# A change to a kernel

A Trainium2 kernel in Tile for eight cores. Each change is traced through the code before it is run; then its result is given, and at the end why.

## The inputs

From the reference program:

~~~python
D_MODEL = 1024
BATCH = 1
SEQ = 512
DEPTH = 2
PLE_DIM = 256
GRID_W = 64
EPS = 1e-6
ROPE_THETA = 10000.0
HA = 4
DH_A = 64
DV_A = 2 * DH_A
WIDTH_A = HA * DV_A
QBLK = 128
CB = 512
CONV_W = 31
HC = 8
DC = 64
WIDTH_C = HC * DC
NA_KR = 8
NA_KC = 16
D_FF = int(math.ceil(8 * D_MODEL / 3 / 256) * 256)
COLS = [
    HA * 2 * DH_A,
    HA * 2 * DH_A,
    WIDTH_A,
    2 * CB,
    WIDTH_C,
    WIDTH_C,
    WIDTH_C,
    3 * D_MODEL,
]
SPLITS = list(np.cumsum(COLS)[:-1].tolist())
D_IN = int(sum(COLS))
kernel_name = "hybrid_diffattn_conformer_natten_block"
_drawn_inputs = setup_float32
def setup_float32(seed: int = 0) -> dict:
    key = jax.random.key(0)
    ks = iter(jax.random.split(key, 32))
    L, D = DEPTH, D_MODEL
    def nrm(shape, scale):
        return jax.random.normal(next(ks), shape, jnp.float32) * scale
    def gain(shape):
        return 1.0 + nrm(shape, 0.02)
    return {
        "x": nrm((BATCH, SEQ, D), 1.0),
        "p": nrm((DEPTH, BATCH, SEQ, PLE_DIM), 1.0),
        "norm_mix": gain((L, D)),
        "w_in": nrm((L, D, D_IN), D ** -0.5),
        "lam_q1": nrm((L, DH_A), 0.1),
        "lam_k1": nrm((L, DH_A), 0.1),
        "lam_q2": nrm((L, DH_A), 0.1),
        "lam_k2": nrm((L, DH_A), 0.1),
        "subln_g": gain((L, DV_A)),
        "conv_w": nrm((L, CONV_W, 1, CB), CONV_W ** -0.5),
        "conv_b": nrm((L, CB), 0.02),
        "cln_g": gain((L, CB)),
        "cln_b": nrm((L, CB), 0.02),
        "rpb": nrm((L, HC, 2 * NA_KR - 1, 2 * NA_KC - 1), 0.02),
        "w_br_a": nrm((L, WIDTH_A, D), WIDTH_A ** -0.5),
        "w_br_b": nrm((L, CB, D), CB ** -0.5),
        "w_br_c": nrm((L, WIDTH_C, D), WIDTH_C ** -0.5),
        "w_o": nrm((L, D, D), D ** -0.5),
        "norm_ffn": gain((L, D)),
        "w_ffn_gate": nrm((L, D, D_FF), D ** -0.5),
        "w_ffn_up": nrm((L, D, D_FF), D ** -0.5),
        "w_ffn_down": nrm((L, D_FF, D), D_FF ** -0.5),
        "norm_ple": gain((L, D)),
        "w_ple_in": nrm((L, PLE_DIM, D), PLE_DIM ** -0.5),
        "w_ple_gate": nrm((L, D, D), D ** -0.5),
        "norm_final": gain((D,)),
    }
def setup_float32(seed=0):
    import zlib
    import numpy as np
    out = dict(_drawn_inputs(seed))
    spreads = {}
    factors = {'norm_mix': 2.743,
     'subln_g': 5.781,
     'conv_b': 3.297,
     'cln_g': 5.805,
     'cln_b': 6.187,
     'rpb': 8.0,
     'norm_ffn': 3.454,
     'norm_ple': 8.0,
     'norm_final': 2.804}
    for name, (base, spread) in spreads.items():
        noise = np.random.default_rng([zlib.crc32(name.encode()), seed]).standard_normal(out[name].shape)
        drawn = base * np.exp(spread * noise) if base else spread * noise
        out[name] = __import__('jax').numpy.asarray(drawn.astype(out[name].dtype))
    for name, factor in factors.items():
        out[name] = (out[name] * factor).astype(out[name].dtype)
    return out
def setup_inputs():
    return {k: jnp.asarray(v).astype(jnp.bfloat16) for k, v in setup_float32(0).items()}
~~~

## The kernel

This version passes the check below. Parts that the changes do not touch are left out, as marked.

~~~python
import math
import numpy as np
import ml_dtypes
import concourse.bass as bass
from concourse import mybir
L, S, D, FF = 2, 512, 1024, 2816
F = 352
EPS = 1e-6
CORES = ("core_a", "core_b", "hbm")
BF = mybir.dt.bfloat16
I32 = mybir.dt.int32
F32 = mybir.dt.float32
FR = mybir.dt.float32r
# ... lines 14 to 17 left out
HALF = 256
# ... lines 19 to 72 left out
def kernel(tc, ins, outs):
# ... lines 74 to 83 left out
    def pool(name, bufs, space=None):
        cm = tc.sbuf_pool(name=name, bufs=bufs) if space is None else (
            tc.psum_pool(name=name, bufs=bufs) if space == "psum" else
            tc.tile_pool(name=name, bufs=bufs, space=bass.MemoryType.DRAM))
        pools.append(cm)
# ... lines 89 to 92 left out
    wk = pool("wk", 2)
    ps = pool("ps", 1, "psum")
    dr = pool("dr", 1, "dram")
    def mm(name, shape=None, dt=F32):
        return ps.tile(shape or [128, 512], dt, name=name, tag="mm", bufs=5)
    def tpt(name, shape, dt=BF):
        return ps.tile(shape, dt, name=name, tag="tp", bufs=2)
    def stt(name, shape):
        return ps.tile(shape, F32, name=name, tag="st", bufs=1)
# ... lines 102 to 119 left out
    def load(out, in_):
        d = nc.sync.dma_start(out=out, in_=in_)
        loads.append(d)
# ... lines 123 to 129 left out
    win, wbra, wbc, wo, wg, wu, wd, wpi, wpg = ([None] * L for _ in range(9))
# ... lines 131 to 134 left out
    def load_win(l, names):
        w = ins["w_in"][l]
        win[l] = win[l] or {}
        for nm, c0, off, n in SEGS:
            if nm not in names:
                continue
            pk, o = PACK.get(nm, (nm, 0))
# ... lines 142 to 146 left out
            for a in range(n // 64):
                b = 8 // (n // 64)
                load(out=t[:, a * b:(a + 1) * b, o:o + n], in_=wv[:, a * b:(a + 1) * b, bass.ds(off, n)])
    MIXSEGS = ("k", "q", "a", "g", "qc", "kc", "vc", "v")
    GATESEGS = ("g0", "g1", "g2")
    def load_mid(l):
# ... lines 153 to 157 left out
        wo[l] = wts.tile([128, 8, 128], BF, name=f"wo{l}", tag=f"wo{l}")
        for a in range(2):
            load(out=wo[l][:, 4 * a:4 * a + 4], in_=ins["w_o"][l].rearrange("(k p) c -> p k c", p=128)[:, 4 * a:4 * a + 4])
    def load_ffn(l):
# ... lines 162 to 164 left out
        for a in range(4):
            for b, nm in enumerate(("w_ffn_gate", "w_ffn_up")):
                load(out=wgu[:, b, 2 * a:2 * a + 2], in_=ins[nm][l].rearrange("(k p) c -> p k c", p=128)[:, 2 * a:2 * a + 2])
# ... lines 168 to 182 left out
        load(out=wpi[l][:], in_=ins["w_ple_in"][l].rearrange("(k p) c -> p k c", p=128))
    cfr = cst.tile([128, 384], FR, name="cft")
    load_win(0, ("k",))
    load_x(2, nc.sync)
    load_x(3, nc.sync)
    load_win(0, ("a", "g"))
    identf = cfr[:, 0:128]
    rotf = cfr[:, 128:256]
    onesf = cfr[:, 256:384]
    nc.gpsimd.tensor_copy(identf, ident)
    nc.gpsimd.tensor_copy(rotf, idt[:, 128:256])
    nc.gpsimd.memset(onesf.bitcast(F32), 1.0)
    load_win(0, ("q",))
    load_win(0, ("qc", "kc"))
    tab = cst.tile([128, 2, S], F32, name="tabt")
    for a in range(2):
        nc.sync.dma_start(out=tab[:, a], in_=tab_d[:, a, :])
    cb = cst.tile([128, cb_np.shape[1] - 256], BF, name="cbt")
    nc.sync.dma_start(out=cb[:], in_=cb_d[:, 256:])
    onecol = cb[:, 0:1]
    sel2 = cb[:, 2:4]
    i2 = cb[:, 4:68]
    mask = cb[:, 68:68 + 768].rearrange("p (t r c) -> p t r c", t=3, r=8)
    nc.sync.dma_start(out=rows[8:9, :], in_=ins["norm_mix"][1:2, bass.ds(pid * 128, 128)])
    nc.sync.dma_start(out=rows[9:11, :], in_=ins["norm_ffn"][:, :])
    nc.sync.dma_start(out=rows[11:13, :], in_=ins["norm_ple"][:, :])
    nc.sync.dma_start(out=rows[13:14, :], in_=ins["norm_final"][:].rearrange("(a b) -> a b", a=1))
    nc.sync.dma_start(out=rows[14:16, :], in_=ins["subln_g"][:, :])
    nc.sync.dma_start(out=rows[16:18, 0:64], in_=ins["conv_b"][:, :])
    nc.sync.dma_start(out=rows[18:20, 0:64], in_=ins["cln_g"][:, :])
    nc.sync.dma_start(out=rows[20:22, 0:64], in_=ins["cln_b"][:, :])
    for i, nm in enumerate(("lam_q1", "lam_k1", "lam_q2", "lam_k2")):
        nc.sync.dma_start(out=rows[22 + 2 * i:24 + 2 * i, 0:64], in_=ins[nm][:, :])
    load_win(0, ("vc", "v"))
    cwr = cst.tile([16, L, 128], BF, name="cwr")
    nc.vector.memset(cwr[:], 0.0)
    for l in range(L):
        w = ins["conv_w"][l].rearrange("t a c -> (t a c)")
        g.dma_start(out=cwr[0:15, l, :], in_=w[0:1920].rearrange("(i c) -> i c", c=128))
        g.dma_start(out=cwr[15:16, l, 0:64], in_=w[1920:1984].rearrange("(i c) -> i c", c=64))
    pad = dr.tile([L, 544], BF, name="rpbpad")
    g.dma_start(out=pad[:, :], in_=zero_d[:, :])
    late = [g.dma_start(out=pad[:, 16:16 + 465], in_=ins["rpb"][:, 0].rearrange("l a b -> l (a b)"))]
# ... lines 226 to 232 stand in the diff
    load_mid(0)
    load_p(0)
    mhalf = cst.tile([128, 4], F32, name="mhalf")
    nc.vector.memset(mhalf[:], -0.5)
    def rsqrt_s(v, n, nm, tail=False, add=None, first=None):
        r = wk.tile([128, n], FR, name=f"r_{nm}", tag=f"nwr{n}", bufs=6)
        if add is not None:
            behind(nc.gpsimd.tensor_tensor(out=v, in0=v, in1=add, op=ALU.add), first)
        last = nc.gpsimd.tensor_tensor(out=r[:], in0=v, in1=mhalf[:, 0:n], op=ALU.pow)
        return (r, last) if tail else r
    order = tc.manual_schedule(engines={mybir.EngineType.PE})
    order.__enter__()
    B = {("cs", 0): rcv.tile([128, 8, 8], F32, name="r_cs")}
    for h in range(2):
        B["y", h] = rcv.tile([128, 8, 384], BF, name=f"r_y{h}")
        for st in ("m", "x2", "x4"):
            B[st, h] = rcv.tile([128, 8, HALF], BF, name=f"r_{st}{h}")
        B["x2s", h] = rcv.tile([128, 8, 2], F32, name=f"r_x2s{h}")
    CA, C1, C2_ = (0, 0, 256), (1, 0, 128), (1, 128, 128)
    for c in (CA, C1, C2_):
        h, o, n = c
        for st in ("d", "x3"):
            B[st, h, o] = rcv.tile([128, 8, n], BF, name=f"r_{st}{h}_{o}")
        for st in ("x3s", "x4s"):
            B[st, h, o] = rcv.tile([128, 8, n // 128], F32, name=f"r_{st}{h}_{o}")
    keys = list(B)
    R = {(k[0], l) + k[1:]: B[k] for l in range(L) for k in keys}
    slots = list(R) + [("x4", l, h, o) for l in range(L) for h, o, n in (CA, C1, C2_)]
    semof = {k: i for i, k in enumerate(slots)}
    def after(ins, anchor):
        tc.add_manual_dep(ins.ins, anchor.ins.name, mybir.DependencyInfo(
            mybir.DependencyClass.Sync, mybir.DependencyReason.DATA), reason="not before the data is due")
    def behind(ins, earlier):
        tc.add_manual_dep(ins.ins, earlier.ins.name, mybir.DependencyInfo(
            mybir.DependencyClass.NoSync, mybir.DependencyReason.DATA), reason="issue order")
    zp = cst.tile([128, 544], BF, name="zp")
    nc.vector.memset(zp[:], 0.0)
    def warm(n):
        t = tpt("wm", [128, 512], F32)
        for _ in range(n):
            nc.tensor.matmul(t[:], lhsT=zp[:, 0:128], rhs=zp[:, 0:512], start=True, stop=True)
    warm(6)
    vp = tpt("vp0", [128, 8])
    nc.tensor.transpose(vp[:], rows0[:], ident[0:8, 0:8])
    vec0 = cst.tile([128, 8], F32, name="vec0")
    nc.vector.tensor_copy(vec0[:], vp[:])
    ssl = cst.tile([128, 4], F32, name="ssl")
    hi = wk.tile([128, 8, S], BF, name="hi", tag="big")
    xa = wts.tile([128, 5, S], FR, name="xa", tag="wgu")
    xb = wk.tile([128, 4, S], FR, name="xb", tag="big")
    xf = [xa[:, k, :] if k < 4 else xb[:, k - 4, :] for k in range(8)]
    wf, rs0 = {}, []
    for nm, tags in (("k", ("wo1", "wbc1")), ("q", ("wpg1", "pin"))):
        wf[nm] = [(cst if tg == "pin" else wts).tile([128, 4, 128], FR, name=f"wf_{nm}{i}", tag=tg)
# ... lines 287 to 293 stand in the diff
    dve, act = [], []
    def load_half(h):
        xt[h] = [mm("xt", [128, 4, HALF], BF) for _ in range(2)]
        for ii in range(2):
            i = 2 * h + ii
            jk = wk.tile([128, D], BF, name="jk", tag="dee")
            if ii:
                dve.append(nc.vector.scalar_tensor_tensor(out=jk[:], in0=xrow[:, i, :], scalar=1.0, in1=xrow[:, i, :],
                                                          op0=ALU.mult, op1=ALU.mult, accum_out=ssl[:, i:i + 1]))
            else:
                act.append(nc.scalar.activation(jk[:], xrow[:, i, :], ACTF.Square, accum_out=ssl[:, i:i + 1]))
            for k in range(8):
                nc.tensor.transpose(xt[h][k // 4][:, k % 4, 128 * ii:128 * ii + 128], xrow[:, i, 128 * k:128 * k + 128], ident)
        hc = slice(HALF * h, HALF * h + HALF)
        dve.append(nc.vector.tensor_tensor(out=xa[:, 0:4, hc], in0=xt[h][0][:], in1=vec0[:, 0:4].unsqueeze(2).to_broadcast([128, 4, HALF]),
                                           op=ALU.mult))
        v = ssl[:, 2 * h:2 * h + 2]
        dve.append(nc.vector.tensor_scalar(out=v, in0=v, scalar1=1.0 / D, scalar2=EPS, op0=ALU.mult, op1=ALU.add))
        rs0.append(rsqrt_s(v, 2, "x0"))
        for k in range(4):
            act.append(nc.scalar.activation(xb[:, k, hc], xt[h][1][:, k, :], ACTF.Copy, scale=vec0[:, 4 + k:5 + k]))
        dve.append(nc.vector.tensor_copy(hi[:, 0:4, hc], xa[:, 0:4, hc].bitcast(F32)))
        act.append(nc.scalar.copy(hi[:, 4:8, hc], xb[:, :, hc].bitcast(F32)))
        for q in (dve, act):
            for a_, b_ in zip(q, q[1:]):
                behind(b_, a_)
            del q[:-1]
    load_half(0)
    warm(6)
    def bcast(rs, nm, n=HALF, copy=True):
        bp = stt("bp", [128, n])
        for i in range(n // 128):
            nc.tensor.matmul(bp[:, 128 * i:128 * i + 128], lhsT=rs[:, i:i + 1].to_broadcast([128, 128]),
                             rhs=identf, start=True, stop=True)
        if not copy:
            return bp
        rb = wk.tile([128, n], F32, name="rb_" + nm, tag="rb", bufs=5)
        nc.scalar.copy(rb[:], bp[:])
        return rb
    xres = cst.tile([128, S], F32, name="xres")
    def setup_res():
        xp = tpt("xp", [128, S])
        for i in range(4):
            nc.tensor.transpose(xp[:, 128 * i:128 * i + 128], xrow[:, i, bass.ds(pid * 128, 128)], ident)
        nc.scalar.copy(xres[:], xp[:])
    an = []
    for j in range(4):
# ... lines 341 to 344 left out
        an.append(t)
# ... lines 346 to 351 left out
    def setup_small():
# ... lines 353 to 355 left out
        prod = cst.tile([64, 4], FR, name="prod")
        nc.vector.tensor_tensor(out=prod[:, 0:2], in0=vec[0:64, 22:24], in1=vec[0:64, 24:26], op=ALU.mult)
        nc.vector.tensor_tensor(out=prod[:, 2:4], in0=vec[0:64, 26:28], in1=vec[0:64, 28:30], op=ALU.mult)
# ... lines 359 to 361 left out
        return prod
    def setup_lam(prod):
        lp = stt("lp", [128, 4])
        nc.tensor.matmul(lp[:], lhsT=onesf[0:64, :], rhs=prod[:], start=True, stop=True)
        le = cst.tile([128, 4], F32, name="le")
        nc.scalar.activation(le[:], lp[:], ACTF.Exp)
        nc.vector.tensor_tensor(out=nlam[:], in0=le[:, 2:4], in1=le[:, 0:2], op=ALU.subtract)
        for l in range(L):
            li = 0.8 - 0.6 * math.exp(-0.3 * l)
            nc.vector.tensor_scalar(out=nlam[:, l:l + 1], in0=nlam[:, l:l + 1], scalar1=-li, scalar2=None, op0=ALU.add)
            nc.vector.tensor_scalar(out=subg[:, l:l + 1], in0=vec[:, 14 + l:15 + l], scalar1=(1.0 - li) * math.sqrt(128.0), scalar2=None, op0=ALU.mult)
    cdiag, bm = [None] * L, [None] * L
    def setup_conv(l):
        cp = tpt("cp", [128, 16])
        nc.tensor.transpose(cp[:], cwr[:, l, :], ident[0:16, 0:16])
        cw = cst.tile([128, 16], BF, name=f"cw{l}")
        nc.vector.tensor_scalar(out=cw[:], in0=cp[:], scalar1=0.5, scalar2=None, op0=ALU.mult)
        dg = cst.tile([128, 8, 2, 64], BF, name=f"dg{l}")
        for a in range(2):
            nc.gpsimd.tensor_tensor(out=dg[:, :, a, :], in0=i2.unsqueeze(1).to_broadcast([128, 8, 64]),
                                    in1=cw[:, 8 * a:8 * a + 8].unsqueeze(2).to_broadcast([128, 8, 64]), op=ALU.mult)
        cdiag[l] = dg
    def setup_bias(l):
        bp = mm("bt", [128, 8, 48])
        for r in range(8):
            nc.tensor.matmul(bp[:], lhsT=hot[:, r, :], rhs=shf[:, l, r:r + 8, :], start=(r == 0), stop=(r == 7))
        t = cst.tile([128, 3, 8, 32], BF, name=f"bm{l}")
        for kind, o in enumerate((16, 8, 0)):
            nc.vector.tensor_tensor(out=t[:, kind], in0=bp[:, :, o:o + 32], in1=mask[:, kind], op=ALU.add)
        bm[l] = t
    pin = [None] * L
    def ple_in(l):
        pT = wk.tile([128, 2, S], BF, name="pT", tag="dee")
        for k in range(2):
            tp = mm("ptp", [128, S], BF)
            for i in range(4):
                nc.tensor.transpose(tp[:, 128 * i:128 * i + 128], prow[l][:, i, 128 * k:128 * k + 128], ident)
            nc.scalar.copy(pT[:, k, :], tp[:])
        pp = mm("pp")
        for k in range(2):
            nc.tensor.matmul(pp[:], lhsT=wpi[l][:, k, :], rhs=pT[:, k, :], start=(k == 0), stop=(k == 1))
        t = cst.tile([128, S], F32, name=f"pin{l}", tag="pin")
        nc.scalar.mul(t[:], pp[:], 0.5)
        pin[l] = t
    coll = tc.collective(replica_groups=GROUP, shared_outs=[B[k][:] for k in keys], sems=len(semof))
    cc = coll.__enter__()
    def gather(key, src, pat="R p f -> S p R f", how="repeat", dst=None):
        dst = R[key][:] if dst is None else dst
        sem = cc.sems[semof[key]]
        inc = cc.remote_dma_broadcast_einops(dst, src, remote_sem=sem, **{how: pat})
        cc.wait_inc(sem, inc, acquire=[dst])
    def hs(h):
        return slice(HALF * h, HALF * h + HALF)
# ... lines 415 to 421 stand in the diff
        return slice(HALF * c[0] + c[1], HALF * c[0] + c[1] + c[2])
    hold = []
    def dve_late(ins):
        if hold:
            behind(ins, hold[-1])
            hold.clear()
        return ins
    def send_stats(key, l, c):
        n = c[2]
        sq = wk.tile([128, n], BF, name="sq", tag="sq")
        nc.scalar.activation(sq[:], xres[:, xc(c)], ACTF.Square)
        sp = stt("sp", [128, 2])
        for i in range(n // 128):
            nc.tensor.matmul(sp[:, i:i + 1], lhsT=sq[:, 128 * i:128 * i + 128], rhs=onecol, start=True, stop=True)
        sv = wk.tile([128, 2], F32, name="sv", tag="sv")
        nc.vector.tensor_scalar(out=sv[:, 0:n // 128], in0=sp[:, 0:n // 128], scalar1=EPS / 8, scalar2=None, op0=ALU.add)
        gather((key, l, c[0]) if key == "x2s" else (key, l, c[0], c[1]), sv[:, 0:n // 128])
    def rstd_rows(keys_, anchor=None):
        w = sum(R[k].shape[2] for k in keys_)
        v = wk.tile([128, w], F32, name="vst", tag="vst")
        o = 0
        for k in keys_:
            m = R[k].shape[2]
            red = nc.vector.tensor_reduce(out=v[:, o:o + m], in_=R[k][:].rearrange("p r f -> p f r"), axis=AX.X, op=ALU.add)
            if anchor is not None:
                after(red, anchor)
            o += m
        hold.append(red)
        return rsqrt_s(v[:], w, keys_[0][0])
    class Layer:
        def __init__(self, l):
            self.l = l
            FD = FR
            self.FD = FD
            self.qk = wk.tile([64, 2, S], FR, name="qk", tag="qk", bufs=1)
            self.kr = wk.tile([128, S], FD, name=f"kr{l}", tag="kr", bufs=1)
            self.qr = wk.tile([128, 2, 128], FD, name=f"qr{l}", tag="qr", bufs=1)
            self.vv = wk.tile([128, 4, 192], BF, name="vv", tag="vv", bufs=1)
            if l == 0:
                self.hT = [hi[:, :, hs(h)] for h in range(2)]
            else:
                self.hT = [R["x4", l - 1, h] for h in range(2)]
            self.RB, self.RS = [None] * 2, [None] * 2
            self.tg, self.ys, self.kb, self.qb, self.frs, self.frw, self.zc = ([None] * 2 for _ in range(7))
            self.dd, self.nn, self.pl = {}, {}, {}
        def proj(self, nm, h, sl=None, n=HALF):
            t = mm(nm + "p", [128, n])
            o = HALF * h if self.l == 0 else 0
            cols = bass.ds(par * 128 + o, 128) if sl else slice(o, o + HALF)
            exact = self.l == 0 and nm in wf
            wt = wf[nm] if exact else win[self.l][nm]
# ... lines 473 to 478 left out
        def k(self, h):
            l = self.l
            t = self.proj("k", h)
            if l > 0:
                self.RS[h] = rstd_rows([("x4s", l - 1) + c[:2] for c in (CA, C1, C2_) if c[0] == h], self.first)
# ... lines 484 to 489 left out
        def q(self, h):
            t = self.proj("q", h, True, 128)
            self.qb[h] = qb = wk.tile([128, 128], self.FD, name=f"qb{self.l}", tag="qb")
            nc.vector.scalar_tensor_tensor(out=qb[:], in0=t[:], scalar=0.125, in1=self.RB[h][:, bass.ds(par * 128, 128)],
                                           op0=ALU.mult, op1=ALU.mult)
        def rope(self, kb, n, cosv, sinv, dst):
            rp = mm("ropeps", [128, n])
            nc.tensor.matmul(rp[:], lhsT=rotf, rhs=kb[:], start=True, stop=True)
            t1 = wk.tile([128, n], F32, name="t1", tag="f1", bufs=9)
            nc.vector.tensor_tensor(out=t1[:], in0=kb[:], in1=cosv, op=ALU.mult)
            t2 = wk.tile([128, n], F32, name="t2", tag="f1", bufs=9)
# ... lines 501 to 504 left out
        def qrot(self, h):
            o = bass.ds(par * 128 + HALF * h, 128)
            self.rope(self.qb[h], 128, tab[:, 0, o], tab[:, 1, o], self.qr[:, h, :])
        def ag(self, h):
            t = self.proj("ag", h)
            tn = wk.tile([128, HALF], F32, name="tn", tag="f1", bufs=9)
            nc.vector.tensor_tensor(out=tn[:], in0=t[:], in1=self.RB[h][:], op=ALU.mult)
            sg = wk.tile([64, HALF], F32, name="sg", tag="f1", bufs=9)
# ... lines 513 to 529 left out
        def v(self, h, i):
            t = mm("vp_", [128, 192])
            for k in range(8):
                nc.tensor.matmul(t[:], lhsT=self.hT[h][:, k, 128 * i:128 * i + 128], rhs=win[self.l]["vv"][:, k, :],
                                 start=(k == 0), stop=(k == 7))
            nc.vector.tensor_scalar(out=self.vv[:, 2 * h + i, :], in0=t[:], scalar1=self.RS[h][:, i:i + 1].bitcast(F32), scalar2=None,
                                    op0=ALU.mult)
        def gate(self, h, b):
            if b == 0:
                self.tg[h] = wk.tile([128, 3, HALF], F32, name="tg", tag="tg")
            tg = self.tg[h]
            t = self.proj(f"g{b}", h)
            dve_late(nc.vector.tensor_tensor(out=tg[:, b, :], in0=t[:], in1=self.RB[h][:], op=ALU.mult))
            nc.scalar.activation(tg[:, b, :], tg[:, b, :], ACTF.Tanh, scale=0.5)
        def conv(self):
            l = self.l
            self.z2 = z2 = wk.tile([64, S], F32, name="z2", tag="z2", bufs=1)
            self.zs = zs = wk.tile([128, S], BF, name="zs", tag="zs", bufs=1)
            zv = z2[:].rearrange("p (w r) -> p r w", r=8)
            for b in range(2):
# ... lines 550 to 554 left out
                zh = wk.tile([64, HALF], F32, name="zh", tag="f1", bufs=9)
# ... lines 556 to 560 left out
        def cstat(self):
# ... lines 562 to 564 left out
            sv = wk.tile([128, 2, 4], F32, name="csv", tag="csv", bufs=1)
            nc.vector.tensor_copy(sv[:], sp[:].rearrange("p i a -> p a i"))
            gather(("cs", self.l, 0), sv[:].rearrange("p a b -> p (a b)"))
        def crows(self):
            g = nc.gpsimd
            r = R["cs", self.l, 0]
            self.cyb = cyb = wk.tile([128, 2, 4], FR, name="cyb", tag="cyb", bufs=1)
            s4 = wk.tile([128, 4, 8], F32, name="s4", tag="s4", bufs=1)
# ... lines 573 to 576 left out
            cv = wk.tile([128, 4], F32, name="cv", tag="cv", bufs=1)
# ... lines 578 to 582 left out
        def ctail(self, h):
# ... lines 584 to 590 left out
            zc = wk.tile([64, HALF], F32, name="zc", tag="f1", bufs=9)
# ... lines 592 to 594 left out
        def ctail2(self, h):
            l, zc = self.l, self.zc[h]
            th = wk.tile([64, HALF], F32, name="th", tag="f1", bufs=9)
# ... lines 598 to 605 left out
        def nscore(self, h):
# ... lines 607 to 616 left out
            nm = wk.tile([128, 2], F32, name="nm", tag="nm")
            nc.vector.tensor_reduce(out=nm[:], in_=sp_[:], axis=AX.X, op=ALU.max, negate=True)
            sm = wk.tile([128, 2], F32, name="sm", tag="sm")
            ee = wk.tile([128, 2, 256], BF, name="ee", tag="ee")
            for jj in range(2):
                nc.scalar.activation(ee[:, jj, :], sp_[:, jj, :], ACTF.Exp, bias=nm[:, jj:jj + 1],
# ... lines 623 to 648 left out
        def dscore(self, h):
            sm = wk.tile([128, 2], F32, name="dsm", tag="dsm")
            nm = wk.tile([128, 2], F32, name="dnm", tag="dnm")
            ee = wk.tile([128, 2, 512], BF, name="dee", tag="dee")
            for c in range(2):
                sp_ = mm("dsp")
                nc.tensor.matmul(sp_[:], lhsT=self.qr[64 * c:64 * c + 64, h, :], rhs=self.kr[64 * c:64 * c + 64, :],
                                 start=True, stop=True)
                nc.vector.tensor_reduce(out=nm[:, c:c + 1], in_=sp_[:], axis=AX.X, op=ALU.max, negate=True)
                nc.scalar.activation(ee[:, c, :], sp_[:], ACTF.Exp, bias=nm[:, c:c + 1], accum_out=sm[:, c:c + 1])
            s0 = wk.tile([128, 2], F32, name="ds0", tag="ds0")
            r1 = wk.tile([128, 1], F32, name="dr1", tag="dr1")
            nc.vector.reciprocal(r1[:], sm[:, 1:2])
            nc.vector.scalar_tensor_tensor(out=r1[:], in0=r1[:], scalar=sm[:, 0:1], in1=nlam[:, self.l:self.l + 1],
                                           op0=ALU.mult, op1=ALU.mult)
            dg = wk.tile([128, 128], BF, name="ddg", tag="ddg")
            nc.vector.tensor_scalar(out=dg[:], in0=ident, scalar1=r1[:], scalar2=None, op0=ALU.mult)
            nc.vector.scalar_tensor_tensor(out=s0[:, 0:1], in0=sm[:, 0:1], scalar=128 * EPS, in1=sm[:, 0:1], op0=ALU.mult, op1=ALU.mult)
            self.dd[h] = (ee, dg, s0)
        def dT(self, h):
            ee, dg, s0 = self.dd[h]
            tp = tpt("dtp", [128, 4, 128], F32)
            for a in range(4):
                ks = slice(128 * a, 128 * a + 128)
                nc.tensor.matmul(tp[:, a, :], lhsT=ee[:, 0, ks], rhs=ident, start=True, stop=False)
                i = nc.tensor.matmul(tp[:, a, :], lhsT=ee[:, 1, ks], rhs=dg[:], start=False, stop=True)
            at = wk.tile([128, 4, 128], BF, name="dat", tag="dat")
            nc.scalar.copy(at[:], tp[:])
            self.dd[h] = (at, s0)
            return i
        def dAV(self, h):
            op = mm("dop", [128, 128])
            for a in range(4):
                i = nc.tensor.matmul(op[:], lhsT=self.dd[h][0][:, a, :], rhs=self.vv[:, a, 64:192], start=(a == 0), stop=(a == 3))
            sq = wk.tile([128, 128], BF, name="dsq", tag="dsq")
            vs = wk.tile([128, 1], F32, name="dvs", tag="dvs")
            nc.scalar.activation(sq[:], op[:], ACTF.Square, accum_out=vs[:])
            rd = rsqrt_s(vs[:], 1, "dr", add=self.dd[h][1][:, 0:1], first=self.crow)
            on = wk.tile([128, 128], BF, name="on", tag="on")
            nc.vector.tensor_scalar(out=on[:], in0=op[:], scalar1=rd[:].bitcast(F32), scalar2=None, op0=ALU.mult)
            self.dd[h] = on
            return i
        def dT2(self, h):
            tp2 = tpt("dtp2", [128, 128])
            nc.tensor.transpose(tp2[:], self.dd[h][:], ident)
# ... lines 694 to 700 stand in the diff
                nc.tensor.matmul(pa[:].rearrange("p (e q) -> p e q", e=2), lhsT=wbra[l][:, k, :],
                                 rhs=yr[:, 2 * k:2 * k + 2, 0:128], start=(k == 0), stop=(k == 3))
            pb = mm("pb", [128, HALF])
            for k in range(8):
                nc.tensor.matmul(pb[:], lhsT=wbc[l][0:64, k, :], rhs=yr[0:64, k, 128:384], start=(k == 0), stop=(k == 7))
            if mid:
                mid()
# ... lines 708 to 713 stand in the diff
                sigm(u[:], self.tg[h][:, b, :], pt[:])
                us.append(u)
                if b == 1:
                    nc.vector.tensor_tensor(out=us[0][:], in0=us[0][:], in1=us[1][:], op=ALU.add)
            ms = wk.tile([128, HALF], BF, name="ms", tag="ms")
            nc.vector.tensor_tensor(out=ms[:], in0=us[0][:], in1=us[2][:], op=ALU.add)
            gather(("m", l, h), ms[:])
        def wo(self, h):
            l = self.l
            c = (h, 0, HALF)
            xg0 = self.scaled(c, vec[:, 9 + l:10 + l])
            t = mm("wop", [128, HALF])
            for k in range(8):
                nc.tensor.matmul(t[:], lhsT=wo[l][:, k, :], rhs=R["m", l, h][:, k, :], start=(k == 0), stop=(k == 7))
            self.update("x2", c, t, hv[:, l:l + 1], xg0)
        def scaled(self, c, gvec):
            xg0 = wk.tile([128, c[2]], F32, name="xg0", tag="f1", bufs=9)
# ... lines 731 to 737 stand in the diff
                                                  op0=ALU.mult, op1=ALU.add)
        def gu(self, h, i, mid=None):
            l, hF = self.l, R["x2", self.l, h]
            n = 128 if i < 2 else 96
            if i == 0:
                self.hff = wk.tile([128, 3, HALF], BF, name="hff", tag="hff")
            p2 = mm("pgu", [128, 2, HALF])
            for b, wt in enumerate((wg[l], wu[l])):
                for k in range(8):
                    m = nc.tensor.matmul(p2[0:n, b, :], lhsT=wt[:, k, 128 * i:128 * i + n], rhs=hF[:, k, :],
                                         start=(k == 0), stop=(k == 7))
                    if i == 0 and b == 0 and k == 0:
                        rs = rstd_rows([("x2s", l, h)], m)
                if i == 0 and b == 1:
                    self.frw[h] = rs
                    self.frs[h] = bcast(rs, "x2")
            frs = self.frs[h]
            gg = wk.tile([128, HALF], F32, name="fgg", tag="f1", bufs=9)
            nc.vector.tensor_tensor(out=gg[0:n, :], in0=p2[0:n, 0, :], in1=frs[0:n, :], op=ALU.mult)
            th = wk.tile([128, HALF], F32, name="fth", tag="f1", bufs=9)
            nc.scalar.activation(th[0:n, :], gg[0:n, :], ACTF.Tanh, scale=0.5)
            ahead = mid() if mid else None
            sg = sigm(th[0:n, :], th[0:n, :], gg[0:n, :])
            if ahead:
                behind(sg, ahead)
            nc.vector.tensor_tensor(out=self.hff[0:n, i, :], in0=th[0:n, :], in1=p2[0:n, 1, :], op=ALU.mult)
        def down(self, c, q):
            l, (h, o, n) = self.l, c
            if q == 0:
                self.ds = wk.tile([128, 8, n], BF, name="dsend", tag="big")
            if n == HALF:
                pd = mm("pd", [128, 2, n])
                for e in range(2):
                    m = 2 * q + e
                    for i in range(3):
                        f = 128 if i < 2 else 96
                        nc.tensor.matmul(pd[:, e, :], lhsT=wd[l][0:f, i, 128 * m:128 * m + 128], rhs=self.hff[0:f, i, :],
                                         start=(i == 0), stop=(i == 2))
                if q % 2 == 0:
                    nc.scalar.copy(self.ds[:, 2 * q:2 * q + 2, :], pd[:])
                else:
                    dve_late(nc.vector.tensor_copy(self.ds[:, 2 * q:2 * q + 2, :], pd[:]))
                end = q == 3
            else:
# ... lines 782 to 784 left out
                    nc.tensor.matmul(pd[:], lhsT=self.hff[0:f, i, o:o + n], rhs=wd[l][0:f, i, 512 * q:512 * q + 512],
                                     start=(i == 0), stop=(i == 2))
                rs = self.frw[h][:, o // 128:o // 128 + 1].bitcast(F32)
                if q == 0:
                    nc.scalar.activation(self.ds[:, 0:4, :], pd[:], ACTF.Copy, scale=rs)
                else:
                    ev = dve_late(nc.vector.tensor_scalar(out=self.ds[:, 4:8, :], in0=pd[:], scalar1=rs, scalar2=None, op0=ALU.mult))
                end = q == 1
            if end:
                gather(("d", l, h, o), self.ds[:], "R p S f -> S p R f", "rearrange")
                if n < HALF:
                    return ev
        def x3(self, c):
            l, (h, o, n) = self.l, c
            xg0 = self.scaled(c, vec[:, 11 + l:12 + l])
            t = mm("dsum", [128, n])
            d = R["d", l, h, o]
            if n == HALF:
                for k in range(8):
                    nc.tensor.matmul(t[:], lhsT=ident, rhs=d[:, k, :], start=(k == 0), stop=(k == 7))
                dx = wk.tile([128, n], F32, name="dx", tag="f1", bufs=9)
                nc.vector.tensor_tensor(out=dx[:], in0=t[:], in1=self.frs[h][:], op=ALU.mult)
                return self.update("x3", c, dx, hv[:, 2 + l:3 + l], xg0)
            for k in range(8):
                nc.tensor.matmul(t[:], lhsT=d[:, k, :], rhs=ident, start=(k == 0), stop=(k == 7))
            return self.update("x3", c, t, hv[:, 2 + l:3 + l], xg0)
        def ple_mm(self, c):
            l, (h, o, n) = self.l, c
            pg = mm("pgp", [128, n])
            for k in range(8):
                m = nc.tensor.matmul(pg[:], lhsT=wpg[l][:, k, :], rhs=R["x3", l, h, o][:, k, :], start=(k == 0), stop=(k == 7))
                if k == 0:
                    rs = rstd_rows([("x3s", l, h, o)], m)
            self.pl[c] = pg, rs
        def ple(self, c, mid=None):
            l, (h, o, n) = self.l, c
            pg, rs = self.pl[c]
            gv = vec[:, 8:9] if l + 1 < L else gfin[:]
            xg0 = self.scaled(c, gv)
            rb = bcast(rs, "x3", n)
            th = wk.tile([128, n], F32, name="pth", tag="f1", bufs=9)
            nc.vector.tensor_tensor(out=th[:], in0=pg[:], in1=rb[:], op=ALU.mult)
            nc.scalar.activation(th[:], th[:], ACTF.Tanh, scale=0.5)
            ahead = mid() if mid else None
# ... lines 829 to 843 stand in the diff
            fo = wk.tile([128, m, 128], BF, name="fo", tag="fo")
            nc.vector.tensor_copy(fo[:], tp[:])
            send_stats("x4s", l, c)
            fr = R["x4", l, h][:].rearrange("p k f -> p (k f)")[:, 8 * o:8 * o + 8 * n].rearrange(
                "p (i k c) -> p i k c", i=m, k=8)
            gather(("x4", l, h, o), fo[:], "R p i c -> S p i R c", dst=fr)
        def final2(self, c):
            l, (h, o, n) = self.l, c
            rr = rstd_rows([("x4s", l, h, o)])
            hold.clear()
            ov = outs[0][0].rearrange("(r w) d -> w r d", w=64)
            for i in range(n // 128):
                fr = R["x4", l, h][:].rearrange("p k f -> p (k f)")[:, 8 * o + D * i:8 * o + D * i + D]
                fn = wk.tile([128, D], BF, name="fn", tag="dee")
                b = 32 * h + o // 8 + 16 * i
                if b % 32 == 0:
                    nc.vector.tensor_scalar(out=fn[:], in0=fr, scalar1=rr[:, i:i + 1].bitcast(F32), scalar2=None, op0=ALU.mult)
                else:
                    nc.vector.tensor_scalar(out=fn[:], in0=fr, scalar1=rr[:, i:i + 1].bitcast(F32), scalar2=None, op0=ALU.mult)
                (nc.sync if b % 32 == 0 else nc.scalar).dma_start(out=ov[b:b + 16], in_=fn[:])
    a = Layer(0)
    a.k(0)
    load_half(1)
    a.ag(0)
    a.q(0)
    a.qkc(0)
    a.krot(0)
    a.qrot(0)
    for l in range(L):
        a.k(1)
        if l > 0:
            gate_[0] = a.first
            load_mid(l)
            load_ffn(l)
        a.ag(1)
        a.q(1)
        a.krot(1)
        if l == 0:
            setup_conv(0)
# ... lines 883 to 893 stand in the diff
            a.dscore(0)
            a.qrot(1)
            a.qkc(1)
        a.v(1, 0)
        a.cstat()
        a.dscore(1)
        a.nscore(0)
        a.v(1, 1)
        a.nscore(1)
        if l == 0:
            load_ffn(l)
            load_win(1, MIXSEGS)
            a.gate(0, 0)
# ... lines 907 to 912 stand in the diff
        a.dAV(0)
        a.dT(1)
# ... lines 915 to 922 stand in the diff
        a.ctail(1)
        a.nT(3)
        a.dAV(1)
        a.ctail2(1)
        a.nAV(2)
        a.nAV(3)
        if l == 0:
            a.gate(0, 2)
# ... lines 931 to 943 stand in the diff
            setup_conv(1)
        a.gu(0, 2)
        a.wo(1)
        a.down(CA, 0)
        a.down(CA, 1)
        send_stats("x2s", l, (1, 0, HALF))
        a.down(CA, 2)
        a.down(CA, 3)
        a.gu(1, 0)
        if l + 1 < L:
            a.gu(1, 1, lambda: a.x3(CA))
            a.gu(1, 2)
            send_stats("x3s", l, CA)
            ple_in(0)
            a.down(C1, 0)
            a.down(C1, 1)
            a.ple_mm(CA)
            a.down(C2_, 0)
            a.ple(CA, lambda: a.down(C2_, 1))
            setup_bias(1)
            a.x3(C1)
            send_stats("x4s", l, CA)
            ple_in(1)
            a.x3(C2_)
            send_stats("x3s", l, C1)
            b = Layer(l + 1)
            b.k(0)
            a.ple_mm(C1)
            send_stats("x3s", l, C2_)
            b.ag(0)
            a.ple_mm(C2_)
            b.krot(0)
            b.q(0)
            a.ple(C1)
            b.qrot(0)
            b.qkc(0)
            a.ple(C2_)
            b.v(0, 0)
            send_stats("x4s", l, C1)
            b.v(0, 1)
            b.gate(0, 0)
            send_stats("x4s", l, C2_)
            b.gate(0, 1)
            b.gate(0, 2)
            a = b
        else:
            a.gu(1, 1)
            a.gu(1, 2)
            a.x3(CA)
            a.down(C1, 0)
            a.down(C1, 1)
            send_stats("x3s", l, CA)
            a.down(C2_, 0)
# ... lines 997 to 1014 stand in the diff
    coll.__exit__(None, None, None)
    for cm in reversed(pools):
        cm.__exit__(None, None, None)
~~~

## The check

Each version is built for the chip and then run in the instruction-level simulator with its race detector on. The run must end, and the outputs must be finite and agree with the reference within bounds. A version can fail by a data race, a semaphore race, a deadlock, NaN or inf, wrong values, a read of memory that it has not written, or a refusal by the build. The simulator fills memory that was never written with NaN and refuses most reads of bytes that still belong to an earlier tile. Tile gives a tile its slot at its first write; tiles of one tag take their slots in the order in which the code first writes them, while other ready work may be reordered; a deadlock over slots is found when the kernel is built. The race detector takes semaphore waits and drains, with what follows from them, as order. Queue order serves between TensorE's matmuls and transposes, except in the row-tile case below; on another engine it does not order a compute instruction's write after an earlier compute instruction's read, whatever the distance. It also counts as data races, when nothing orders them, two engines on one PSUM bank and 32-partition quadrant, reads included; two matmuls from different row tiles of one tiling mode into one bank and quadrant; and two Pool instructions in which different Q7 cores both read or both write the same 16 partitions, the cores being counted from each operand's start partition. A wait on an engine's compute instruction covers its earlier compute instructions. Most reads of SBUF or PSUM bytes last written under another tensor's name are refused, padding included.

## Change 1, to the kernel above

~~~diff
--- before.py
+++ after.py
@@ -226,7 +226,7 @@
     shf = cst.tile([16, L, 15, 48], BF, name="shf")
     for l in range(L):
         pbase = pad[l, :]
-        g.dma_start(out=shf[:, l], in_=bass.AP(pbase.tensor, pbase.offset, [[1, 16], [31, 15], [1, 48]]))
+        late.append(g.dma_start(out=shf[:, l], in_=bass.AP(pbase.tensor, pbase.offset, [[1, 16], [31, 15], [1, 48]])))
     hot = cst.tile([16, 8, 128], BF, name="hot")
     late.append(g.dma_start(out=hot[:].rearrange("p a b -> p (a b)"), in_=hot_d[:, :]))
     load_win(0, GATESEGS)
@@ -287,7 +287,7 @@
                   for i, tg in enumerate(tags)]
         for i in range(2):
             cast = nc.gpsimd.tensor_copy(wf[nm][i][:], win[0][nm][:, 4 * i:4 * i + 4, :])
-        if nm == "k":
+        if nm == "q":
             for d in late:
                 behind(d, cast)
     xt = [None] * 2
@@ -415,7 +415,7 @@
     def sigm(out, t, v):
         return nc.vector.scalar_tensor_tensor(out=out, in0=t, scalar=1.0, in1=v, op0=ALU.add, op1=ALU.mult)
     def send_main(key, l, h, gvec):
-        xgb = wk.tile([128, HALF], BF, name="xgb", tag="xgb")
+        xgb = wk.tile([128, HALF], BF, name="xgb", tag="xgb", bufs=3)
         nc.vector.tensor_scalar(out=xgb[:], in0=xres[:, hs(h)], scalar1=gvec, scalar2=None, op0=ALU.mult)
         gather((key, l, h), xgb[:])
     def xc(c):
@@ -694,7 +694,7 @@
             nc.scalar.activation(self.ysend(h)[:, 0:128], tp2[:], ACTF.Copy, scale=subg[:, self.l:self.l + 1])
         def send_y(self, h):
             gather(("y", self.l, h), self.ysend(h)[:])
-        def branches(self, h, mid=None):
+        def branches(self, h, mid=None, end=None):
             l, yr = self.l, R["y", self.l, h]
             pa = mm("pa", [128, HALF])
             for k in range(4):
@@ -708,6 +708,8 @@
             pc = mm("pc", [128, HALF])
             for k in range(8):
                 nc.tensor.matmul(pc[:], lhsT=wbc[l][64:128, k, :], rhs=yr[64:128, k, 128:384], start=(k == 0), stop=(k == 7))
+            if end:
+                end()
             us = []
             for b, pt in enumerate((pa, pb, pc)):
                 u = wk.tile([128, HALF], F32, name=f"u{b}", tag="f1", bufs=9)
@@ -731,7 +733,7 @@
             nc.vector.tensor_scalar(out=xg0[:], in0=xres[:, xc(c)], scalar1=gvec, scalar2=None, op0=ALU.mult)
             return xg0
         def update(self, key, c, half, hg, xg0):
-            xgb = wk.tile([128, c[2]], BF, name="xgb", tag="xgb")
+            xgb = wk.tile([128, c[2]], BF, name="xgb", tag="xgb", bufs=3)
             nc.vector.scalar_tensor_tensor(out=xgb[:], in0=half[:], scalar=hg, in1=xg0[:], op0=ALU.mult, op1=ALU.add)
             gather((key, self.l, c[0]) if key == "x2" else (key, self.l, c[0], c[1]), xgb[:])
             return nc.vector.scalar_tensor_tensor(out=xres[:, xc(c)], in0=half[:], scalar=0.5, in1=xres[:, xc(c)],
@@ -829,15 +831,14 @@
             sg = sigm(th[:], th[:], pin[l][:, xc(c)])
             if ahead:
                 behind(sg, ahead)
-            self.xgb = xgb = wk.tile([128, n], BF, name="xgb", tag="xgb")
+            self.xgb = xgb = wk.tile([128, n], BF, name="xgb", tag="xgb", bufs=3)
             nc.vector.scalar_tensor_tensor(out=xgb[:], in0=th[:], scalar=gv, in1=xg0[:], op0=ALU.mult, op1=ALU.add)
             if l + 1 < L:
                 gather(("x4", l, h, o), xgb[:], dst=R["x4", l, h][:, :, o:o + n])
             nc.vector.tensor_tensor(out=xres[:, xc(c)], in0=xres[:, xc(c)], in1=th[:], op=ALU.add)
-        def final(self, c):
+        def final(self, c, xgb):
             l, (h, o, n) = self.l, c
             m = n // 128
-            xgb = self.xgb
             tp = mm("ftp", [128, m, 128], BF)
             for i in range(m):
                 nc.tensor.transpose(tp[:, i, :], xgb[:, 128 * i:128 * i + 128], ident)
@@ -883,11 +884,11 @@
             prod = setup_small()
             a.qkc(1)
             a.v(0, 0)
-            setup_lam(prod)
             a.v(0, 1)
             a.dscore(0)
             a.conv()
             a.qrot(1)
+            setup_lam(prod)
             setup_bias(0)
         else:
             a.conv()
@@ -907,6 +908,8 @@
             setup_res()
         a.crows()
         a.dT(0)
+        if l == 0:
+            a.gate(0, 1)
         a.nT(0)
         a.nT(1)
         a.ctail(0)
@@ -915,8 +918,6 @@
         a.ctail2(0)
         a.nAV(0)
         a.nAV(1)
-        if l == 0:
-            a.gate(0, 1)
         a.nT(2)
         a.dT2(0)
         a.send_y(0)
@@ -931,13 +932,15 @@
         a.dT2(1)
         a.send_y(1)
         a.branches(0)
-        for b in range(3):
-            a.gate(1, b)
+        a.gate(1, 0)
+        a.gate(1, 1)
         if l == 0:
             load_win(1, GATESEGS)
             load_p(1)
-        a.wo(0)
-        a.branches(1, lambda: send_stats("x2s", l, CA))
+        def fill():
+            send_stats("x2s", l, CA)
+            a.gate(1, 2)
+        a.branches(1, lambda: a.wo(0), fill)
         a.gu(0, 0)
         a.gu(0, 1)
         if l == 0:
@@ -997,18 +1000,19 @@
             a.down(C2_, 1)
             a.ple_mm(CA)
             a.x3(C1)
-            a.ple(CA)
             send_stats("x3s", l, C1)
-            a.x3(C2_)
-            a.final(CA)
+            a.ple(CA, lambda: a.x3(C2_))
+            xa_ = a.xgb
             send_stats("x3s", l, C2_)
             a.ple_mm(C1)
             a.ple(C1)
+            xb_ = a.xgb
+            a.final(CA, xa_)
             a.ple_mm(C2_)
-            a.final(C1)
+            a.final(C1, xb_)
+            a.ple(C2_)
             a.final2(CA)
-            a.ple(C2_)
-            a.final(C2_)
+            a.final(C2_, a.xgb)
             a.final2(C1)
             a.final2(C2_)
     order.__exit__(None, None, None)
~~~

### Trace

1. Hunks, in order.
 - h1: each `shf` load is appended to `late`.
 - h2: `late` is put behind the second "q" cast, where it was behind the "k" cast.
 - h3, h6, h7: tag `xgb` goes to 3 slots; `final` takes its tile as an argument.
 - h4, h5: `branches` gains `end`, run after the `pc` matmuls.
 - h8: `setup_lam(prod)` moves from after `a.v(0, 0)` to after `a.qrot(1)`. It touches `le`, `nlam`, `subg` and tag `st`.
 - h9, h10: `gate(0, 1)` moves up, to after `dT(0)`.
 - h11: `gate(1, 2)` and the CA x2 statistics move into `fill`; `wo(0)` becomes `mid` of `branches(1)`.
 - h12: the last layer's tail is reordered.

2. h1 and h2. Could the later anchor close a cycle? `behind` is a NoSync edge from the "q" cast to DMAs traced earlier. The cast reads `win[0]["q"]`, loaded by `load` on `nc.sync`, and writes `wf_q` tiles in tags `wpg1` and `pin`. None of these reads `pad`, `shf` or `hot`. The first printed reader of `shf` and `hot` is `setup_bias(0)`, far later. `shf` reads `pad`, whose writes are earlier in the code, so that data dependency still holds. No path leads from a late DMA back to the cast.

3. h3 space: one more [128, 256] bf16 slot is 512 bytes per partition. The total cannot be formed from the printed lines.

4. h8. `setup_lam` contains the only printed writes of `nlam`: `nc.vector.tensor_tensor(out=nlam[:], in0=le[:, 2:4], in1=le[:, 0:2], ...)` and then, for each l, `nlam[:, l:l + 1]` plus `-li`. Who reads it? `dscore` does, as `in1=nlam[:, self.l:self.l + 1]` of the op that scales `r1`. The new l == 0 order is `setup_small`, `qkc(1)`, `v(0, 0)`, `v(0, 1)`, `dscore(0)`, `conv`, `qrot(1)`, `setup_lam(prod)`, `setup_bias(0)`.

5. Is the read in `dscore` deferred? The method's body emits its instructions when called. After the two exps for c = 0 and 1 come `reciprocal(r1, sm[:, 1:2])` and then the `scalar_tensor_tensor` reading `nlam[:, 0:1]`. At that point `setup_lam` has not been called. Dependencies follow the order in which the code states accesses, so this read has no earlier writer and the later `out=nlam[:]` is only a write after it. Reordering of ready work cannot bring the write forward, because it would be held behind the read.

6. Could another write come first? `setup_small` prints writes of `prod` only, with lines 353 to 355 and 359 to 361 left out; lines 341 to 344 and 346 to 351, where `nlam` may be created, are left out too. A fill there cannot be seen. Even so, the value needed is exp(q2·k2) − exp(q1·k1) − li, which needs `lp`, the PE product made inside `setup_lam`. No earlier printed line makes `lp`, so `dscore(0)` of layer 0 has no correct λ in any case. On the printed lines the bytes are simply unwritten: a [128, 1] operand of an SBUF tile that has not had its first write, and so has no slot. In the version before, `setup_lam` ran ahead of `dscore(0)`, which closed this.

7. `subg`, also written by `setup_lam`, is read in `dT2(0)`, well after the new position. Only `nlam` is exposed. `dscore(1)` and layer 1's calls also come after the write. One call out of four is hit, on every core.

8. h9 and h10: `gate(0, 1)` writes `tg[0][:, 1]`. `gate(0, 0)` allocates that tile earlier, and `branches(0)` reads it later. This one is in order.

9. h4, h5 and h11, tag `mm` with 5 banks. In `branches(1)` the live tiles are `pa`, `pb`, `wop`, `pc` and then `g2p`, five at most. `wop` is freed by `update`, while `g2p` is freed by the DVE multiply in `gate`. Earlier gate and `branches(0)` tiles are freed by DVE work that waits for no later PE instruction. `tg[1][:, 2]` is written inside `fill`, before the `us` loop reads it. `wo(0)` waits for `R["m", l, 0]`, sent at the end of `branches(0)` on every core, ahead of `branches(1)`. `send_stats` reads `xres` after the `update` in `wo(0)`. The sends remain x2, x2s, m(1). Nothing cycles here.

10. h12. The six `xgb` tiles of the tail are x3 CA, x3 C1, x3 C2, ple CA (`xa_`), ple C1 (`xb_`) and ple C2. The sixth is first written after `final(CA, xa_)` and `final(C1, xb_)` on PE, so `xa_` and `xb_` have been read by their transposes; the third slot only waits for a send. `x3(C2_)` inside `ple(CA)` needs `d` C2, sent by `down(C2_, 1)` beforehand. `send_stats` for x3s C2 reads columns that `ple(C2_)` changes later; those for x4s CA and x4s C1 follow `ple(CA)` and `ple(C1)`. Columns of CA, C1 and C2 are disjoint, and each gather keeps its own semaphore. `ftp`, `dsum` and `pgp` stay within 5 banks.

11. Weighing. The only fault found is step 5, and it is certain on every schedule: layer 0's `dscore(0)` reads `nlam` before its first write. It is met when the kernel is traced, or at the latest as a read of unwritten SBUF in the simulator. NaN in the outputs would be its consequence, and wrong values would need a hidden fill. The forecast is a refusal for reading memory never written.

Verdict before the run: it reads memory that it has not written, or goes out of bounds (chance of passing: 3 in 100).

### Result

The version read memory that it had not written, or went out of bounds.

~~~text
concourse.bass_interp.WorkerFailure: Worker process crashed during simulation: 1 (exit code 1), 2 (exit code 1), 3 (exit code 1), 4 (exit code 1), 5 (exit code 1), 6 (exit code 1), 7 (exit code 1), 8 (exit code 1)
Worker 1 raised RuntimeError: Attempt to read data for sbuf tensor nlam_304 (id: 72) accessed memory that's uninitialized
(The other workers' errors are in this exception's `raised`, and on stderr.)
~~~

## Trying a fix

Step 5 found this fault: the uninitialized sbuf tensor `nlam_304` (id: 72) in worker 1's message is `nlam`, read by layer 0's `dscore(0)` ahead of `setup_lam(prod)`. The call must precede `dscore(0)`; placing it after `a.v(0, 1)` keeps part of the delay.

~~~diff
--- before.py
+++ after.py
@@ -886,8 +886,8 @@
             a.v(0, 0)
             a.v(0, 1)
+            setup_lam(prod)
             a.dscore(0)
             a.conv()
             a.qrot(1)
-            setup_lam(prod)
             setup_bias(0)
         else:
~~~

`nlam` is written before its first reader. The `st` tile `lp` needs only `prod` and `onesf` and is freed by the Exp, so it closes no cycle, and no tile is added. The failing version already passed the build, so its slots fitted. What remains is a second fault in the tail or around `fill`, hidden by the early stop; `load_win(1, GATESEGS)` now precedes `gate(1, 2)`, a likely slot wait but no visible cycle. Passing is likely. Chance of passing: 88 in 100.

The patched version passed the check.

The run confirms that the earlier call cures the fault and that the other hunks pass with it; none was tested alone, and the patched version was not run on a chip. It adds no extra order. It gives up moving `setup_lam(prod)` past `dscore(0)`, `conv` and `qrot(1)`, and keeps a delay of one call. The slot wait that the forecast calls likely for `load_win(1, GATESEGS)` is a guess at left-out lines. No other printed place needs mending.

## Why change 1 failed

Tile takes dependencies from the order in which the code states accesses. A read stated before its buffer's first write has no producer to wait for, and the later write is held behind the read. Before the change `setup_lam(prod)` stood ahead of `dscore(0)`, so the read had a writer to wait for.

A chip would be harmed too: by the code, layer 0's first query block would scale its second softmax by stale SBUF bytes instead of λ.

The trace in hindsight. The forecast was right. Steps 4 and 5 decided it, and they hold.

Step 6 rested on left-out lines, where a fill of `nlam` might have stood; the message settles that nothing had written the bytes read. Step 6's clause that the tile "has no slot" is not what was reported: the build finished and the read failed in simulation, which step 11 allowed as "at the latest". The patched version keeps every other hunk, so the doubts about the `mm` banks, the three `xgb` slots, the moved gates, `fill` and the late DMAs are settled for the check only, and for the hunks together.

To carry over. When a setup call is moved later in a Tile kernel, list each buffer it writes and find the first reader of each in the new code order; Tile does not make a read wait for a write that the code states after it.
